# Stacking the real and imaginary state products of the SSM output into one full-height contraction, with the C scratch layout and state staging moved to match

A Trainium2 kernel in raw Bass, reviewed for correctness before it was run.

## The reference

~~~python
import math
import jax, jax.numpy as jnp
from jax import lax
import numpy as np
D_MODEL = 2048
BATCH = 1
SEQ = 512
DEPTH = 1
DEC_BATCH = 8
DEC_SEQ = 16
PAST_LEN = 128
CHUNK = 64
SSM_WIDTH = D_MODEL // 2
SSM_GROUP = 16
SSM_GROUPS = SSM_WIDTH // SSM_GROUP
SSM_STATE = 64
HEAD_DIM = 64
N_HEADS = (D_MODEL // 2) // HEAD_DIM
N_KV_HEADS = max(1, N_HEADS // 8)
GQA_GROUP = N_HEADS // N_KV_HEADS
ATTN_WIDTH = N_HEADS * HEAD_DIM
KV_WIDTH = N_KV_HEADS * HEAD_DIM
WINDOW = 128
BAND_CHUNKS = -(-WINDOW // CHUNK)
SCALE = HEAD_DIM ** -0.5
N_BUCKETS = 32
MAX_DISTANCE = 128
EPS = 1e-6
IN_WIDTH = 2 * SSM_WIDTH + 2 * ATTN_WIDTH + 2 * KV_WIDTH + 2 * D_MODEL
SPLITS = (SSM_WIDTH,
          2 * SSM_WIDTH,
          2 * SSM_WIDTH + ATTN_WIDTH,
          2 * SSM_WIDTH + ATTN_WIDTH + KV_WIDTH,
          2 * SSM_WIDTH + ATTN_WIDTH + 2 * KV_WIDTH,
          2 * SSM_WIDTH + 2 * ATTN_WIDTH + 2 * KV_WIDTH,
          2 * SSM_WIDTH + 2 * ATTN_WIDTH + 2 * KV_WIDTH + D_MODEL)
kernel_name = "hybrid_s5_swa_sink_stream_step"
def _rmsnorm(x, g):
    xf = x.astype(jnp.float32)
    y = xf * lax.rsqrt(jnp.mean(xf * xf, axis=-1, keepdims=True) + EPS) * g.astype(jnp.float32)
    return y.astype(x.dtype)
def _t5_bucket(rel):
    half = N_BUCKETS // 2
    n = -rel
    ret = jnp.where(n < 0, half, 0)
    n = jnp.abs(n)
    max_exact = half // 2
    nf = jnp.maximum(n, 1).astype(jnp.float32)
    large = max_exact + (jnp.log(nf / max_exact) / math.log(MAX_DISTANCE / max_exact)
                         * (half - max_exact)).astype(jnp.int32)
    large = jnp.minimum(large, half - 1)
    return ret + jnp.where(n < max_exact, n, large)
def _rel_bias(rel, table):
    b = table.astype(jnp.float32)[_t5_bucket(rel)]
    b = jnp.moveaxis(b, -1, 0)
    return b.reshape(N_KV_HEADS, GQA_GROUP, rel.shape[0], rel.shape[1])
def _sink_softmax(s, sinks):
    sk = sinks.astype(jnp.float32).reshape(N_KV_HEADS, GQA_GROUP, 1, 1)
    m = jnp.maximum(jnp.max(s, axis=-1, keepdims=True), sk)
    e = jnp.exp(s - m)
    return e / (jnp.sum(e, axis=-1, keepdims=True) + jnp.exp(sk - m))
def _mixer_inputs(x, norm_gain, w_in, q_gain, k_gain):
    B, L = x.shape[0], x.shape[1]
    h = _rmsnorm(x, norm_gain) @ w_in
    u, z_a, q, k, v, z_b, g_a, g_b = jnp.split(h, SPLITS, axis=-1)
    q = _rmsnorm(q.reshape(B, L, N_HEADS, HEAD_DIM), q_gain)
    k = _rmsnorm(k.reshape(B, L, N_KV_HEADS, HEAD_DIM), k_gain)
    v = v.reshape(B, L, N_KV_HEADS, HEAD_DIM)
    return u, z_a, q, k, v, z_b, g_a, g_b
def _discretize(a_re, a_im, log_dt, b_re, b_im):
    a_re = a_re.astype(jnp.float32)
    a_im = a_im.astype(jnp.float32)
    b_re = b_re.astype(jnp.float32)
    b_im = b_im.astype(jnp.float32)
    dt = jnp.exp(log_dt.astype(jnp.float32))[:, None]
    mag = jnp.exp(a_re * dt)
    ang = a_im * dt
    lam_re = mag * jnp.cos(ang)
    lam_im = mag * jnp.sin(ang)
    den = a_re * a_re + a_im * a_im
    cr = ((lam_re - 1.0) * a_re + lam_im * a_im) / den
    ci = (lam_im * a_re - (lam_re - 1.0) * a_im) / den
    bb_re = cr[..., None] * b_re - ci[..., None] * b_im
    bb_im = cr[..., None] * b_im + ci[..., None] * b_re
    return lam_re, lam_im, bb_re, bb_im
def _combine(e1, e2):
    a1r, a1i, b1r, b1i = e1
    a2r, a2i, b2r, b2i = e2
    return (a2r * a1r - a2i * a1i,
            a2r * a1i + a2i * a1r,
            a2r * b1r - a2i * b1i + b2r,
            a2r * b1i + a2i * b1r + b2i)
def _s5(u, h0_re, h0_im, lam_re, lam_im, bb_re, bb_im, c_re, c_im, d_skip):
    B, L = u.shape[0], u.shape[1]
    uf = u.astype(jnp.float32).reshape(B, L, SSM_GROUPS, SSM_GROUP)
    bu_re = jnp.einsum('blgc,gpc->blgp', uf, bb_re)
    bu_im = jnp.einsum('blgc,gpc->blgp', uf, bb_im)
    a_re = jnp.broadcast_to(lam_re, (1, L, SSM_GROUPS, SSM_STATE))
    a_im = jnp.broadcast_to(lam_im, (1, L, SSM_GROUPS, SSM_STATE))
    acum_re, acum_im, h_re, h_im = lax.associative_scan(_combine, (a_re, a_im, bu_re, bu_im), axis=1)
    if h0_re is not None:
        h0r = h0_re.astype(jnp.float32)[:, None]
        h0i = h0_im.astype(jnp.float32)[:, None]
        h_re, h_im = (h_re + acum_re * h0r - acum_im * h0i,
                      h_im + acum_re * h0i + acum_im * h0r)
    y = (jnp.einsum('blgp,gcp->blgc', h_re, c_re.astype(jnp.float32))
         - jnp.einsum('blgp,gcp->blgc', h_im, c_im.astype(jnp.float32)))
    y = y.reshape(B, L, SSM_WIDTH) + d_skip.astype(jnp.float32) * u.astype(jnp.float32)
    return y.astype(u.dtype), h_re[:, -1], h_im[:, -1]
def _band_attention(q, k, v, rel_table, sinks):
    B, L = q.shape[0], q.shape[1]
    nc = L // CHUNK
    span = (BAND_CHUNKS + 1) * CHUNK
    qb = q.reshape(B, nc, CHUNK, N_KV_HEADS, GQA_GROUP, HEAD_DIM)
    def band(t):
        tc = t.reshape(B, nc, CHUNK, N_KV_HEADS, HEAD_DIM)
        tp = jnp.concatenate([jnp.zeros((B, BAND_CHUNKS) + tc.shape[2:], t.dtype), tc], axis=1)
        return jnp.concatenate([tp[:, j:j + nc] for j in range(BAND_CHUNKS + 1)], axis=2)
    kb, vb = band(k), band(v)
    s = jnp.einsum('bnqhgd,bnshd->bnhgqs', qb, kb).astype(jnp.float32) * SCALE
    q_off = jnp.arange(CHUNK)
    s_off = jnp.arange(span)
    rel = s_off[None, :] - BAND_CHUNKS * CHUNK - q_off[:, None]
    s = s + _rel_bias(rel, rel_table)
    key_chunk = jnp.arange(nc)[:, None] - BAND_CHUNKS + s_off[None, :] // CHUNK
    s = jnp.where((key_chunk >= 0)[None, :, None, None, None, :], s, -jnp.inf)
    p = _sink_softmax(s, sinks)
    o = jnp.einsum('bnhgqs,bnshd->bnqhgd', p.astype(vb.dtype), vb)
    return o.reshape(B, L, ATTN_WIDTH)
def _cached_attention(q, k, v, cache_k, cache_v, rel_table, sinks):
    Bd, T = q.shape[0], q.shape[1]
    R = cache_k.shape[1]
    kk = jnp.concatenate([cache_k.astype(k.dtype), k], axis=1)
    vv = jnp.concatenate([cache_v.astype(v.dtype), v], axis=1)
    qg = q.reshape(Bd, T, N_KV_HEADS, GQA_GROUP, HEAD_DIM)
    s = jnp.einsum('bqhgd,bshd->bhgqs', qg, kk).astype(jnp.float32) * SCALE
    rel = jnp.arange(R + T)[None, :] - R - jnp.arange(T)[:, None]
    s = s + _rel_bias(rel, rel_table)
    p = _sink_softmax(s, sinks)
    o = jnp.einsum('bhgqs,bshd->bqhgd', p.astype(vv.dtype), vv)
    return o.reshape(Bd, T, ATTN_WIDTH)
def _merge(x, y_ssm, z_a, o_attn, z_b, g_a, g_b, w_glu, b_glu, w_out_a, w_out_b, w_o):
    g = jax.nn.gelu(y_ssm, approximate=False)
    br_a = g * jax.nn.sigmoid(g @ w_glu + b_glu) * jax.nn.silu(z_a)
    br_b = o_attn * jax.nn.silu(z_b)
    mixed = jax.nn.sigmoid(g_a) * (br_a @ w_out_a) + jax.nn.sigmoid(g_b) * (br_b @ w_out_b)
    return x + mixed @ w_o
def setup_inputs(seed: int = 0) -> dict:
    key = jax.random.key(seed)
    ks = jax.random.split(key, 26)
    f32 = jnp.float32
    n = lambda k, s: jax.random.normal(k, s, f32)
    rows = min(WINDOW, PAST_LEN)
    return {
        "x_prompt": n(ks[0], (BATCH, SEQ, D_MODEL)),
        "x_sample": n(ks[1], (DEC_BATCH, DEC_SEQ, D_MODEL)),
        "cache_k": n(ks[2], (DEPTH, DEC_BATCH, rows, N_KV_HEADS, HEAD_DIM)),
        "cache_v": n(ks[3], (DEPTH, DEC_BATCH, rows, N_KV_HEADS, HEAD_DIM)),
        "state_ssm_re": 0.5 * n(ks[4], (DEPTH, DEC_BATCH, SSM_GROUPS, SSM_STATE)),
        "state_ssm_im": 0.5 * n(ks[5], (DEPTH, DEC_BATCH, SSM_GROUPS, SSM_STATE)),
        "norm_gain": 1.0 + 0.01 * n(ks[6], (DEPTH, D_MODEL)),
        "w_in": n(ks[7], (DEPTH, D_MODEL, IN_WIDTH)) * D_MODEL ** -0.5,
        "ssm_a_re": -0.5 + 0.01 * n(ks[8], (DEPTH, SSM_GROUPS, SSM_STATE)),
        "ssm_a_im": math.pi * jnp.arange(SSM_STATE, dtype=f32) + 0.01 * n(ks[9], (DEPTH, SSM_GROUPS, SSM_STATE)),
        "ssm_log_dt": jax.random.uniform(ks[10], (DEPTH, SSM_GROUPS), f32, math.log(1e-3), math.log(1e-1)),
        "ssm_b_re": n(ks[11], (DEPTH, SSM_GROUPS, SSM_STATE, SSM_GROUP)) * (2 * SSM_GROUP) ** -0.5,
        "ssm_b_im": n(ks[12], (DEPTH, SSM_GROUPS, SSM_STATE, SSM_GROUP)) * (2 * SSM_GROUP) ** -0.5,
        "ssm_c_re": n(ks[13], (DEPTH, SSM_GROUPS, SSM_GROUP, SSM_STATE)) * SSM_STATE ** -0.5,
        "ssm_c_im": n(ks[14], (DEPTH, SSM_GROUPS, SSM_GROUP, SSM_STATE)) * SSM_STATE ** -0.5,
        "ssm_d": n(ks[15], (DEPTH, SSM_WIDTH)),
        "w_glu": n(ks[16], (DEPTH, SSM_WIDTH, SSM_WIDTH)) * SSM_WIDTH ** -0.5,
        "b_glu": 0.01 * n(ks[17], (DEPTH, SSM_WIDTH)),
        "q_gain": 1.0 + 0.01 * n(ks[18], (DEPTH, HEAD_DIM)),
        "k_gain": 1.0 + 0.01 * n(ks[19], (DEPTH, HEAD_DIM)),
        "attn_sinks": n(ks[20], (DEPTH, N_HEADS)),
        "rel_bias": 0.5 * n(ks[21], (N_BUCKETS, N_HEADS)),
        "w_out_a": n(ks[22], (DEPTH, SSM_WIDTH, D_MODEL)) * SSM_WIDTH ** -0.5,
        "w_out_b": n(ks[23], (DEPTH, ATTN_WIDTH, D_MODEL)) * ATTN_WIDTH ** -0.5,
        "w_o": n(ks[24], (DEPTH, D_MODEL, D_MODEL)) * D_MODEL ** -0.5,
    }
def reference(x_prompt, x_sample, cache_k, cache_v, state_ssm_re, state_ssm_im,
              norm_gain, w_in, ssm_a_re, ssm_a_im, ssm_log_dt, ssm_b_re, ssm_b_im,
              ssm_c_re, ssm_c_im, ssm_d, w_glu, b_glu, q_gain, k_gain, attn_sinks,
              rel_bias, w_out_a, w_out_b, w_o):
    y_p, y_s = x_prompt, x_sample
    p_re, p_im, p_k, p_v = [], [], [], []
    s_re, s_im, s_k, s_v = [], [], [], []
    for l in range(DEPTH):
        lam_re, lam_im, bb_re, bb_im = _discretize(ssm_a_re[l], ssm_a_im[l], ssm_log_dt[l],
                                                   ssm_b_re[l], ssm_b_im[l])
        u, z_a, q, k, v, z_b, g_a, g_b = _mixer_inputs(y_p, norm_gain[l], w_in[l], q_gain[l], k_gain[l])
        y_ssm, h_re, h_im = _s5(u, None, None, lam_re, lam_im, bb_re, bb_im,
                                ssm_c_re[l], ssm_c_im[l], ssm_d[l])
        o = _band_attention(q, k, v, rel_bias, attn_sinks[l])
        y_p = _merge(y_p, y_ssm, z_a, o, z_b, g_a, g_b, w_glu[l], b_glu[l], w_out_a[l], w_out_b[l], w_o[l])
        keep = min(WINDOW, k.shape[1])
        p_re.append(h_re)
        p_im.append(h_im)
        p_k.append(k[:, -keep:])
        p_v.append(v[:, -keep:])
        u, z_a, q, k, v, z_b, g_a, g_b = _mixer_inputs(y_s, norm_gain[l], w_in[l], q_gain[l], k_gain[l])
        y_ssm, h_re, h_im = _s5(u, state_ssm_re[l], state_ssm_im[l], lam_re, lam_im, bb_re, bb_im,
                                ssm_c_re[l], ssm_c_im[l], ssm_d[l])
        o = _cached_attention(q, k, v, cache_k[l], cache_v[l], rel_bias, attn_sinks[l])
        y_s = _merge(y_s, y_ssm, z_a, o, z_b, g_a, g_b, w_glu[l], b_glu[l], w_out_a[l], w_out_b[l], w_o[l])
        s_re.append(h_re)
        s_im.append(h_im)
        s_k.append(k)
        s_v.append(v)
    prompt_ssm_re = jnp.stack(p_re)
    prompt_ssm_im = jnp.stack(p_im)
    prompt_k = jnp.stack(p_k)
    prompt_v = jnp.stack(p_v)
    sample_ssm_re = jnp.stack(s_re)
    sample_ssm_im = jnp.stack(s_im)
    sample_k = jnp.stack(s_k)
    sample_v = jnp.stack(s_v)
    return (y_p, y_s, prompt_ssm_re, prompt_ssm_im, prompt_k, prompt_v,
            sample_ssm_re, sample_ssm_im, sample_k, sample_v)
_drawn_inputs = setup_inputs
def setup_inputs(seed=0):
    import zlib
    import numpy as np
    out = dict(_drawn_inputs(seed))
    spreads = {}
    factors = {'norm_gain': 5.43,
     'ssm_a_re': 16.326,
     'b_glu': 64.0,
     'q_gain': 8.0,
     'k_gain': 5.497,
     'attn_sinks': 64.0,
     'rel_bias': 3.012,
     'cache_k': 3.414,
     'cache_v': 8.0}
    for name, (base, spread) in spreads.items():
        noise = np.random.default_rng([zlib.crc32(name.encode()), seed]).standard_normal(out[name].shape)
        drawn = base * np.exp(spread * noise) if base else spread * noise
        out[name] = __import__('jax').numpy.asarray(drawn.astype(out[name].dtype))
    for name, factor in factors.items():
        out[name] = (out[name] * factor).astype(out[name].dtype)
    return out
~~~

## The kernel before

This version passed the check below.

Parts that the change does not touch are left out, as marked.

~~~python
from contextlib import ExitStack
import concourse.bass as bass
from concourse import mybir
F32 = mybir.dt.float32
F32R = mybir.dt.float32r
ALU = mybir.AluOpType
ACT = mybir.ActivationFunctionType
AX = mybir.AxisListType
ds = bass.ds
P = 128
D = 2048
KT = D // P
PROMPT, SB, ST = 512, 8, 16
TOK = PROMPT + SB * ST
HALF = TOK // 2
W = 1024
HT = W // P
GROUPS, CH, NS = 64, 16, 64
PAIRS = GROUPS // 2
STEP = 8
NCH = TOK // STEP
PCH = PROMPT // STEP
BLK = 8
HD, QC, BAND, PAD = 64, 64, 192, 128
SKEYS = PAD + ST
KVW = PAD + TOK
SCALE = HD ** -0.5
EPS = 1e-6
RELW = 256
MASK = -1e30
N_UNITS = 102
U_K, U_V, U_Q, U_Z, U_G, U_GLU, U_OUT, U_WO = 8, 9, 10, 18, 34, 66, 70, 86
TWO_PI = 6.283185307179586
ROUND = 12582912.0
PI_IN = 3.1415925
SBUF0 = 16512
BRB_AT = ((), (), (0, 1), (2, 3), (4, 5), (6, 7), (), ())
# ... lines 38 to 45 left out
    def loop(self, i, per):
        self.start = self.base + self.n
        self.base, self.n, self.per = self.start + i * per, 0, per
    def end(self, count):
        assert self.n == self.per, (self.n, self.per)
        self.base, self.n = self.start + self.per * count, 0
def build(nc, xT, gain, wts, cst, onehot, rel_tab, sinks, sinks_s, a_re, a_im, log_dt, b_re, b_im, c_re, c_im,
          dskip, states, bglu, qg, kg, ckT, cv,
          yT, h_prompt, h_sample, k_out, v_out):
    ctx = ExitStack()
    def dram(name, shape):
        return nc.dram_tensor(name, shape, F32, kind="Internal").ap()
    u_scr = dram("u_scr", (HT, P, TOK))
    q_scr = dram("q_scr", (16, HD, TOK))
    k_scr = dram("k_scr", (2, HD + 1, KVW))
    v_scr = dram("v_scr", (KVW, P))
    f_scr = dram("f_scr", (16, QC, RELW))
    b_scr = dram("b_scr", (P, PAIRS, 2, P))
    c_scr = dram("c_scr", (P, PAIRS, 2, P))
    m_scr = dram("m_scr", (GROUPS, CH, P))
    z_scr = dram("z_scr", (16, P, TOK))
    g_scr = dram("g_scr", (32, P, TOK))
    gel_scr = dram("gel_scr", (HT, 8, CH, STEP, NCH))
    o_scr = dram("o_scr", (HT, P, TOK))
    def at(name, off, shape, dt=F32):
        return nc.alloc_sbuf_tensor_at(name, shape, dt, offset=SBUF0 + 4 * off)
    X, M, R, T, E, S = 0, 20480, 30720, 43008, 48128, 50688
    x_hi = at("x_hi", X, [P, KT, TOK], F32R)
    x_lo = at("x_lo", X + 10240, [P, KT, TOK], F32R)
    g_hi = at("g_hi", X, [P, HT, TOK], F32R)
    g_lo = at("g_lo", X + 5120, [P, HT, TOK], F32R)
    bra_hi = at("bra_hi", X + 10240, [P, HT, TOK], F32R)
    bra_lo = at("bra_lo", X + 15360, [P, HT, TOK], F32R)
    za_in = at("za_in", X + 15360, [P, HT, TOK])
    mixed = at("mixed", X, [P, KT, TOK])
    mix_hi = at("mix_hi", X + 10240, [P, KT, TOK], F32R)
    mix_lo = at("mix_lo", M, [P, KT, TOK], F32R)
# ... lines 83 to 86 left out
    u_raw = [at(f"u_raw{i}", M + 640 * (14 + i), [P, TOK]) for i in range(2)]
    powers = at("powers", M, [P, BLK, 2, 2, (STEP + 1) * CH])
    bT = at("bT", M + 4608, [P, BLK, 2, P])
    kk = at("kk", M + 6656, [32, BLK, P])
    dI = at("dI", M + 7680, [32, BLK, CH])
    bdiag = at("bdiag", M + 7808, [P, BLK, 2, 2 * CH])
    pt1 = at("pt1", M + 8320, [P, BLK, 2, 2, CH])
    pt2 = at("pt2", M + 8832, [P, BLK, 2, 2, CH])
    U = at("U", M, [P, GROUPS, NCH])
    Bst = [at(f"Bst{i}", M + 5120 + 2048 * i, [P, BLK, 2, P]) for i in range(2)]
    H = at("H", M + 5120, [P, PAIRS, 2, NCH])
    rc1 = at("rc1", M, [P, PAIRS, 2])
    rc2 = at("rc2", M + 64, [P, PAIRS, 2])
    hs_in = at("hs_in", M + 256, [P, PAIRS, 2, SB])
    hs_t1 = at("hs_t1", M + 768, [P, PAIRS, 2, SB])
    hs_t2 = at("hs_t2", M + 1280, [P, PAIRS, 2, SB])
    biasS = at("biasS", M + 0, [P, 2, SKEYS])
    Kb = at("Kb", M + 288, [HD + 1, BAND])
    Vm = at("Vm", M + 480, [P, HD])
    Vt = at("Vt", M + 544, [HD, HD])
    PTm = at("PTm", M + 608, [P, 512])
    PTt = at("PTt", M + 1120, [HD, 512])
    Qs = at("Qs", M + 1632, [HD, 16, ST])
    Ks = at("Ks", M + 1888, [HD, 2, SKEYS])
    Vsm = at("Vsm", M + 2176, [P, P])
    Vst = at("Vst", M + 2304, [ST, P])
    Mst = at("Mst", M + 2432, [P, 8, P])
    Cst = at("Cst", M + 3456, [P, 4, 2, P])
    Ust = at("Ust", M + 4480, [P, 8, NCH])
    raw = [at(f"raw{i}", R + 2048 * i, [P, D]) for i in range(2)]
    w_hi = [at(f"w_hi{i}", R + 4096 + 4096 * i, [P, D], F32R) for i in range(2)]
    w_lo = [at(f"w_lo{i}", R + 6144 + 4096 * i, [P, D], F32R) for i in range(2)]
    sq = [at(f"sq{i}", T + 640 * i, [P, TOK]) for i in range(2)]
    ssum = at("ssum", T + 1280, [P, TOK])
    sp = {n: at(f"sp_{n}", T + 1920 + 32 * i, [P, PAIRS]) for i, n in enumerate(
        "are aim dt arg mag ang t k ks r rc rs sn cs den lr li nr cr ci x1 x2 p2r p2i p4r p4i y1 y2".split())}
    bre = at("bre", T + 2816, [P, PAIRS, CH])
    bim = at("bim", T + 3328, [P, PAIRS, CH])
    cre = at("cre", T + 3840, [P, PAIRS, CH])
    cim = at("cim", T + 4352, [P, PAIRS, CH])
    hot = at("hot", T + 4864, [32, RELW])
    V = at("V", T, [P, PAIRS, 2, NCH])
    bias = at("bias", T + 2560, [P, 8, BAND])
    Sb = at("Sb", T + 4096, [P, 4, BAND])
    Ob = at("Ob", T + 4864, [P, 256])
    G = [at(f"G{i}", (T, M + 5120)[i], [P, 4, TOK]) for i in range(2)]
    h_fin = at("h_fin", E + 1920, [P, PAIRS, 2])
    hs_fin = at("hs_fin", E + 1984, [P, PAIRS, 2, SB])
    zbt = [at(f"zbt{i}", E + 1280 + 256 * i, [P, (256, 256, P)[i]]) for i in range(3)]
    PTsm = at("PTsm", E + 2048 - 128, [P, 256])
    PTst = at("PTst", E + 2048 + 128, [ST, 256])
    Eb = [at(f"E{i}", E + 640 * i, [P, TOK]) for i in range(4)]
    rinv = at("rinv", S, [P, TOK])
    Qp = at("Qp", S + 640, [HD + 1, 8, QC])
    Hst = at("Hst", S + 1152, [P, 4, 2, NCH])
    ident = at("ident", S + 1792, [P, P])
    bones = at("bones", S + 1920, [P, P])
    lr8 = at("lr8", S + 2048, [P, PAIRS, 2])
    li8 = at("li8", S + 2112, [P, PAIRS, 2])
    small_at = S + 2176
    def small(name, shape):
        nonlocal small_at
        small_at += -(-shape[1] // 8) * 8
        return at(name, small_at - -(-shape[1] // 8) * 8, shape)
    gcol = small("gcol", [P, KT])
    bcol = small("bcol", [P, HT])
    qgc = small("qgc", [P, 1])
    kgc = small("kgc", [P, 1])
    sk = small("sk", [P, 8])
    nsk = small("nsk", [P, 8])
    skS = small("skS", [P, 2])
    nskS = small("nskS", [P, 2])
    mx = small("mx", [P, 4])
# ... lines 160 to 164 left out
    rec = small("rec", [P, 4])
    dsk = small("dsk", [32, PAIRS])
    tab = small("tab", [32, 16])
    diag = small("diag", [32, CH])
    mask_row = at("mask_row", E + 1280, [1, KVW])
    zeros = at("zeros", E + 2056, [P, P])
# ... lines 171 to 173 left out
    with ctx:
        def sem(name):
            return ctx.enter_context(nc.semaphore(name))
        ps = ctx.enter_context(nc.psum_tensor("ps", [P, 8, 512], F32))
# ... lines 178 to 195 left out
        bt_ready, bt_copied = sem("bt_ready"), sem("bt_copied")
        blk_stored, c_stored = sem("blk_stored"), sem("c_stored")
        u_stored = [sem(f"u_stored{p}") for p in range(2)]
        sq_done, norm_ready, normed = sem("sq_done"), sem("norm_ready"), sem("normed")
# ... lines 200 to 209 left out
        zb_loaded, o_loaded = [sem(f"zb_loaded{i}") for i in range(3)], [sem(f"o_loaded{i}") for i in range(2)]
        y_loaded, h_staged, y_done = sem("y_loaded"), sem("h_staged"), sem("y_done")
        gelu_done, gelu_stored = sem("gelu_done"), sem("gelu_stored")
        qk_loaded, vb_loaded, smp_loaded = sem("qk_loaded"), sem("vb_loaded"), sem("smp_loaded")
# ... lines 214 to 248 left out
        def _(spe):
# ... lines 250 to 269 left out
            for g2 in range(2):
                spe.dma_start(sp["dt"][64 * g2:64 * g2 + 64, :],
                              log_dt[g2:g2 + 1, :].broadcast_to([64, PAIRS])).then_inc(ssm_loaded, 16)
                spe.dma_start(sk[64 * g2:64 * g2 + 64, :], sinks[g2:g2 + 1, :].broadcast_to([64, 8])).then_inc(ssm_loaded, 16)
            for h in range(8):
                spe.dma_start(skS[16 * h:16 * h + 16, :], sinks_s[h:h + 1, :].broadcast_to([16, 2])).then_inc(ssm_loaded, 16)
# ... lines 276 to 311 left out
        def _(pe):
# ... lines 313 to 322 left out
            def product(outs, p, k0, nk, act_tiles, before=None):
# ... lines 324 to 327 left out
                return last
            def in_unit(n, p, before=None, whole=True):
                if whole:
                    pe.wait_ge(w_split, n + 1)
# ... lines 332 to 355 left out
            pe.wait_ge(small_loaded, SMALL * 16)
            nc.tensor.matmul(ps[0:16, 6, 0:RELW], tab[:], hot[:], start=True, stop=True).then_inc(rel_ready, 1)
            pe.wait_ge(ssum_done, 1)
            pe.wait_ge(prep, 5)
            sum_squares(ssum, 4, ones).then_inc(ss_ready, 1)
            def ssm_mats(i):
                pe.wait_ge(mats_ready, i + 1)
                for j in range(BLK):
                    for ri in range(2):
                        last = nc.tensor.matmul(ps[0:32, 4 + j // 4, (j % 4) * P:(j % 4 + 1) * P],
                                                bdiag[:, j, ri, :], powers[:, j, 0, ri, 0:P],
                                                start=(ri == 0), stop=(ri == 1))
                last.then_inc(kk_ready, 1)
                for half in range(2):
                    if half:
                        pe.wait_ge(kk_copied, i + 1)
                    for j in range(4):
                        for ri in range(2):
                            s = 2 * j + ri
                            last = nc.tensor.transpose(ps[:, (6, 4)[half] + s // 4, (s % 4) * P:(s % 4 + 1) * P],
                                                       powers[:, 4 * half + j, 1, ri, 0:P], ident[:])
                    last.then_inc(bt_ready, 1)
            in_unit(2, 0, parts_of_unit2, False)
            in_unit(3, 1)
            in_unit(4, 0)
# ... lines 381 to 393 left out
            def k_and_v(k):
                if k == 2:
# ... lines 396 to 399 left out
                    for j in range(5):
                        last = nc.tensor.transpose(ps[:, 6 + j // 4, (j % 4) * P:(j % 4 + 1) * P],
                                                   Eb[1][:, j * P:(j + 1) * P], ident[:])
                    last.then_inc(v_trans, 1)
# ... lines 404 to 424 left out
            for b in range(8):
                if b == 4:
                    in_unit(U_Z + 2, 0)
                if b % 2 == 0:
                    pe.wait_ge(bst_loaded[b // 2 % 2], 16 * (b // 4 + 1))
                if b >= 2:
                    pe.wait_ge(v_evac[b % 2], b // 2)
                for j in range(4):
                    for g2 in range(2):
                        for ri in range(2):
                            col = (2 * (j % 2) + ri) * NCH
                            last = nc.tensor.matmul(ps[64 * g2:64 * g2 + 64, 4 + 2 * (b % 2) + j // 2, col:col + NCH],
                                                    Bst[b // 2 % 2][:, 4 * (b % 2) + j, ri, 64 * g2:64 * g2 + 64],
                                                    U[:, 2 * (4 * b + j) + g2, :], start=True, stop=True)
                last.then_inc(v_ready, 1)
            in_unit(U_Z + 3, 1)
            with pe.Fori(2, 8) as i:
                for p in range(2):
                    in_unit(U_Z + 2 * i + p, p)
            def y_unit(c):
                pe.wait_ge(y_loaded, 272 * c + 272)
                pe.wait_ge(h_staged, c + 1)
                for g in range(8):
                    r = 64 * (g % 2)
                    out = ps[:, 6 + g % 2, (g // 2) * NCH:(g // 2 + 1) * NCH]
                    nc.tensor.matmul(out, Mst[:, g, :], Ust[:, g, :], start=True, stop=False)
                    for ri in range(2):
                        last = nc.tensor.matmul(out, Cst[r:r + 64, g // 2, ri, :], Hst[r:r + 64, g // 2, ri, :],
                                                start=False, stop=(ri == 1))
                last.then_inc(y_done, 1)
            def scores(c, kv):
                pe.wait_ge(qk_loaded, 64 * c + 32 * kv + 32)
                for j in range(4):
                    last = nc.tensor.matmul(ps[:, 4 + j // 2, (j % 2) * BAND:(j % 2 + 1) * BAND],
                                            Qp[:, 2 * j:2 * j + 2, :].rearrange("p a q -> p (a q)"), Kb[:],
                                            start=True, stop=True)
                last.then_inc(scored, 1)
            def turn():
                for j in range(4):
                    nc.tensor.transpose(ps[:, 6, j * P:(j + 1) * P], Sb[:, j, 0:P], ident[:])
                    last = nc.tensor.transpose(ps[0:64, 7, j * P:(j + 1) * P], Sb[:, j, P:BAND], ident[:])
                last.then_inc(turned, 1)
            def weigh(bank):
                for par in range(2):
                    out = ps[64 * par:64 * par + 64, bank, 0:256].rearrange("p (j q) -> p j q", j=4)
                    nc.tensor.matmul(out, Vm[:], PTm[:].rearrange("k (j a q) -> k j a q", j=4, a=2)[:, :, par, :],
                                     start=True, stop=False)
                    last = nc.tensor.matmul(out, Vt[:],
                                            PTt[:].rearrange("k (j a q) -> k j a q", j=4, a=2)[:, :, par, :],
                                            start=False, stop=True)
                last.then_inc(pv_done, 1)
            with pe.Fori(0, 8) as c:
# ... lines 477 to 493 left out
                for kv in range(2):
                    last = nc.tensor.matmul(ps[:, 5, kv * SKEYS:(kv + 1) * SKEYS],
                                            Qs[:, 8 * kv:8 * kv + 8, :].rearrange("p a q -> p (a q)"),
                                            Ks[:, kv, :], start=True, stop=True)
                last.then_inc(scored, 1)
                in_unit(n + 3, 1)
# ... lines 500 to 502 left out
                for kv in range(2):
                    nc.tensor.transpose(ps[:, 6, kv * P:(kv + 1) * P], smp[:, kv * SKEYS:kv * SKEYS + P], ident[:])
                    last = nc.tensor.transpose(ps[0:ST, 7, kv * P:(kv + 1) * P],
                                               smp[:, kv * SKEYS + P:(kv + 1) * SKEYS], ident[:])
                last.then_inc(turned, 1)
# ... lines 508 to 511 left out
                for kv in range(2):
                    for par in range(2):
                        out = ps[64 * par:64 * par + 64, 4, kv * 64:kv * 64 + 64].rearrange("p (j q) -> p j q", j=4)
                        nc.tensor.matmul(out, Vsm[:, 64 * kv:64 * kv + 64],
                                         PTsm[:, kv * P:(kv + 1) * P].rearrange("k (j a q) -> k j a q", j=4, a=2)[:, :, par, :],
                                         start=True, stop=False)
                        last = nc.tensor.matmul(out, Vst[:, 64 * kv:64 * kv + 64],
                                                PTst[:, kv * P:(kv + 1) * P].rearrange("k (j a q) -> k j a q", j=4, a=2)[:, :, par, :],
                                                start=False, stop=True)
                last.then_inc(pv_done, 1)
            def glu_unit(n, p, first=False):
                pe.wait_ge(w_split, n + 1)
                pe.wait_ge(acc_free, n - 1)
# ... lines 525 to 528 left out
                product(acc4(p, 1), p, HT, HT, g_tiles).then_inc(proj_done, 1)
            glu_unit(U_GLU, 0, True)
            pe.wait_ge(o_copied, 24)
            glu_unit(U_GLU + 1, 1)
            glu_unit(U_GLU + 2, 0)
            glu_unit(U_GLU + 3, 1)
            def out_unit(n, p, first=False):
                pe.wait_ge(w_split, n + 1)
                pe.wait_ge(acc_free, n - 1)
# ... lines 538 to 541 left out
                product(acc4(p, 1), p, HT, HT, bra_tiles, ready).then_inc(proj_done, 1)
            out_unit(U_OUT, 0, True)
            out_unit(U_OUT + 1, 1)
            with pe.Fori(1, 8) as i:
# ... lines 546 to 557 left out
        def _(act):
# ... lines 559 to 562 left out
            def hi(n, p, k):
                act.wait_ge(w_loaded[p], 16 * k + 16 * p - 16)
                act.wait_ge(proj_done, n - 1)
                A(w_hi[p][:], raw[p][:], ACT.Copy).then_inc(w_hi_done, 1)
            load(gcol[:], gain, small_loaded)
            load(tab[:], rel_tab, small_loaded)
            load(hot[:], onehot, small_loaded)
            def hi_part2(q):
# ... lines 571 to 573 left out
                else:
                    act.wait_ge(proj_done, 1)
                A(w_hi[0][:, quarter(q)], raw[0][:, quarter(q)], ACT.Copy).then_inc(part_hi if q < 3 else w_hi_done, 1)
            act.wait_ge(small_loaded, SMALL * 16)
            for k in range(KT):
                if k % 4 == 0:
                    q = k // 4
                    for p in range(2):
                        act.wait_ge(part_loaded[2 * q + p], 16)
                        A(w_hi[p][:, quarter(q)], raw[p][:, quarter(q)], ACT.Copy).then_inc(part_hi if q < 3 else w_hi_done, 1)
                if k >= KT - 2:
                    hi_part2(k - KT + 2)
                act.wait_ge(x_loaded[k], 16)
                A(x_hi[:, k, :], x_raw[:, k, :], ACT.Copy, scale=gcol[:, k:k + 1]).then_inc(x_hi_done, 1)
                if k == 0:
                    A(ssum[:], x_raw[:, 0, :], ACT.Square).then_inc(x_sq, 1)
# ... lines 590 to 597 left out
            for p in range(2):
                act.wait_ge(proj_done, p + 1)
                A(halves(u_raw[p][:]), acc(p), ACT.Copy).then_inc(acc_free, 1)
            def root(var, count):
                act.wait_ge(var_ready, count + 1)
# ... lines 603 to 605 left out
            act.wait_ge(proj_done, 2)
            A(w_hi[1][:], raw[1][:], ACT.Copy).then_inc(w_hi_done, 1)
            act.wait_ge(rel_ready, 1)
            A(fsb[:], ps[0:16, 6, 0:RELW], ACT.Copy).then_inc(rel_copied, 1)
            act.wait_ge(rel_copied, 1)
            load(f_scr, fsb[:].unsqueeze(1).broadcast_to([16, QC, RELW]), f_stored)
            act.wait_ge(prep, 5)
            for kv in range(2):
                load(k_scr[kv, 0:HD, 0:PAD], zeros[0:HD, :], pads_stored)
                load(k_scr[kv, HD:HD + 1, :], mask_row[:], pads_stored)
            load(v_scr[0:PAD, :], zeros[:], pads_stored)
            def store_u(n, p, i):
                hi(n + 2, p, i + 1)
                act.wait_ge(acc_free, n + 1)
                act.dma_start(u_scr[ds(n, 1)].rearrange("a p n -> (a p) n"), Eb[p][:]).then_inc(u_stored[p], 16)
            def store_c(i):
                act.wait_ge(mats_ready, i + 1)
                for r in range(2):
                    act.dma_start(c_scr[:, ds(BLK * i, BLK), r],
                                  powers[:, :, 0, r, CH:(STEP + 1) * CH]).then_inc(c_stored, 16)
            def ssm_evac(i):
                store_c(i)
                if i:
                    act.wait_ge(blk_stored, 48 * i)
                act.wait_ge(kk_ready, i + 1)
                A(kk[:], ps[0:32, 4:6, :].rearrange("p b (j n) -> p (b j) n", j=4), ACT.Copy).then_inc(kk_copied, 1)
                for half in range(2):
                    act.wait_ge(bt_ready, 2 * i + half + 1)
                    b0 = (6, 4)[half]
                    dst = bT[:, 4 * half:4 * half + 4].rearrange("p (b j) r n -> p b j r n", b=2)
                    src = ps[:, b0:b0 + 2, :].rearrange("p b (j r n) -> p b j r n", j=2, r=2)
                    A(dst[:, :, :, 0], src[:, :, :, 0], ACT.Copy)
                    A(dst[:, :, :, 1], src[:, :, :, 1], ACT.Copy, scale=-1.0).then_inc(bt_copied, 1)
            def ssm_store(i):
                act.wait_ge(bt_copied, 2 * i + 2)
                act.dma_start(b_scr[:, ds(BLK * i, BLK)], bT[:]).then_inc(blk_stored, 16)
                act.wait_ge(kk_sum, i + 1)
                for g2 in range(2):
                    act.dma_start(m_scr.rearrange("(j a) c n -> a c j n", a=2)[g2][:, ds(BLK * i, BLK)],
                                  kk[16 * g2:16 * g2 + 16]).then_inc(blk_stored, 16)
            for p in range(2):
                act.wait_ge(u_first, p + 1)
# ... lines 648 to 675 left out
            act.wait_ge(v_trans, 1)
            A(vN[:].rearrange("p j n -> p (j n)")[:, 0:512], ps[:, 6, :], ACT.Copy).then_inc(v_copied, 1)
            A(vN[:, 4, :], ps[:, 7, 0:P], ACT.Copy).then_inc(v_copied, 1)
            act.wait_ge(v_copied, 2)
            load(v_scr[PAD:KVW, :].rearrange("(j p) n -> p j n", p=P), vN[:], v_stored)
# ... lines 681 to 690 left out
            def square_q(i, p):
                act.wait_ge(acc_free, U_Q + 2 * i + p + 1)
                A(Eb[2 + p][:], Eb[p][:], ACT.Square).then_inc(sq_done, 1)
            for p in range(2):
                square_q(0, p)
            ssm_store(3)
            def finish_q(i):
                root(Eb[2], 2 * i + 2)
                store_q(i, 0)
                root(Eb[3], 2 * i + 3)
                hi(U_Q + 2 * i + 4, 0, U_Q // 2 + i + 2)
                store_q(i, 1)
            def squares_q(i):
                square_q(i, 0)
                hi(U_Q + 2 * i + 3, 1, U_Q // 2 + i + 1)
                square_q(i, 1)
            finish_q(0)
            act.wait_ge(blk_stored, 48 * 4)
            act.wait_ge(c_stored, 32 * 4)
            for p in range(2):
                act.wait_ge(u_stored[p], 64)
            for s in range(STEP):
                load(U[16 * (7 - s):16 * (8 - s)], u_scr.rearrange("t (g c) (s k) -> s c (t g) k", g=8, s=STEP)[s], u_loaded)
            for b in range(2):
                load(Bst[b][:], b_scr[:, BLK * b:BLK * b + BLK], bst_loaded[b])
            squares_q(1)
            with act.Fori(2, 4) as i:
                finish_q(i - 1)
                squares_q(i)
            finish_q(3)
            def gate(func, scr, n, idx, p, i, split=True):
                if split:
                    hi(n + 2, p, i + 1)
                act.wait_ge(acc_free, n + 1)
                A(Eb[p][:], Eb[p][:], func).then_inc(gated, 1)
                act.wait_ge(gated, idx + 1)
                act.dma_start(scr, Eb[p][:]).then_inc(z_stored[p], 16)
            def gate_z(i, p, split=True):
                gate(ACT.Silu, z_scr[ds(2 * i + p, 1)].rearrange("a p n -> (a p) n"), U_Z + 2 * i + p, 2 * i + p, p,
                     U_Z // 2 + i, split)
            gate_z(0, 0, False)
            gate_z(0, 1)
            for b in range(8):
                if b == 4:
                    gate_z(1, 0)
                act.wait_ge(v_ready, b + 1)
                if b % 2 == 0:
                    A(V_part(b), V_psum(b), ACT.Copy).then_inc(v_evac[0], 1)
                if b in (1, 3):
                    load(Bst[b // 2][:], b_scr[:, BLK * (b // 2 + 2):BLK * (b // 2 + 3)], bst_loaded[b // 2])
            load(hs_in[:], states, states_loaded)
            gate_z(1, 1)
            def load_y(c):
                for s in range(STEP):
                    r = 16 * (7 - s)
                    load(Mst[r:r + 16, :, 16 * s:P], m_scr[ds(8 * c, 8), :, 0:P - 16 * s].rearrange("g c n -> c g n"),
                         y_loaded)
                    load(Ust[r:r + 16], u_scr[ds(c, 1), :, NCH * s:NCH * s + NCH].rearrange("t (g c) k -> c (t g) k", g=8),
                         y_loaded)
                load(Cst[:], c_scr[:, ds(4 * c, 4)], y_loaded)
            def stage_h(c):
                A(Hst[:].rearrange("p j r n -> p (j r n)"),
                  H[:].rearrange("p j r n -> p (j r n)")[:, ds(640 * c, 640)], ACT.Copy).then_inc(h_staged, 1)
            def load_qk(c, kv):
                load(Qp[0:HD], q_scr[8 * kv:8 * kv + 8, :, ds(QC * c, QC)].rearrange("h d n -> d h n"), qk_loaded)
                load(Kb[:], k_scr[kv, :, ds(QC * c, BAND)], qk_loaded)
            act.wait_ge(m_zeroed, 1)
            load_y(0)
            with act.Fori(2, 7) as i:
                for p in range(2):
                    gate_z(i, p)
            act.wait_ge(scan_done, 1)
            stage_h(0)
            for p in range(2):
                act.wait_ge(q_stored[p], 64)
            act.wait_ge(kv_stored, 64)
            act.wait_ge(v_stored, 16)
            load_qk(0, 0)
            flat = f_scr.rearrange("h q w -> h (q w)")
            for g2 in range(2):
                load(bias[64 * g2:64 * g2 + 64], skew(flat.rearrange("(j a) n -> a j n", a=2)[g2], QC, BAND), bias_loaded)
            for h in range(8):
                load(biasS[16 * h:16 * h + 16], skew(flat.rearrange("(k h) n -> h k n", k=2)[h], ST, SKEYS), bias_loaded)
# ... lines 774 to 798 left out
            def g_body(c, last):
# ... lines 800 to 806 left out
                load(Vst[:], v_scr[ds(PAD + PROMPT + ST * c, ST), :], smp_loaded)
                act.wait_ge(o_copied, 3 * c)
                for kv in range(2):
                    load_zb(c, kv)
                load(zbt[2][:].rearrange("p (j q) -> p j q", j=8),
                     z_scr[8:16, :, ds(PROMPT + ST * c, ST)].rearrange("j p q -> p j q"), zb_loaded[2])
                gate_g(c, 0)
                act.wait_ge(y_done, c + 1)
                A(Ust[:].rearrange("p (g b) k -> p b g k", b=2),
                  ps[:, 6:8, 0:4 * NCH].rearrange("p b (g k) -> p b g k", g=4), ACT.Gelu).then_inc(gelu_done, 1)
                act.wait_ge(gelu_done, c + 1)
                for t in range(STEP):
                    act.dma_start(gel_scr[ds(c, 1), :, :, t, :].rearrange("a g c k -> c (a g) k"),
                                  Ust[16 * t:16 * t + 16]).then_inc(gelu_stored, 16)
                act.wait_ge(scored, 3 * c + 1)
                load_qk(c, 1)
                exps(c, 0, 4, BAND)
                if last:
                    act.wait_ge(h_staged, 8)
                    act.wait_ge(gelu_stored, 128 * 7)
                    for t in range(HT - 1):
                        load_gel(t)
                gate_g(c, 1)
                exps(c, 1, 4, BAND)
                act.wait_ge(pv_done, 3 * c + 1)
                load_v(c, 1)
                act.wait_ge(o_copied, 3 * c + 1)
                act.dma_start(o_scr[0:4, :, ds(QC * c, QC)].rearrange("j p q -> p j q"),
                              Ob[:].rearrange("p (j q) -> p j q", j=4)).then_inc(o_stored, 16)
                gate_g(c, 2)
                if last:
                    act.wait_ge(gelu_stored, 128 * 8)
                    load_gel(HT - 1)
                    exps(c, 2, 2, SKEYS)
                    act.wait_ge(gel_loaded, 16 * HT)
                    act.wait_ge(proj_done, U_GLU)
                    load(za_in[:], z_scr[0:8].rearrange("t p n -> p t n"), za_loaded)
                    for t in range(HT):
                        A(g_hi[:, t, :].rearrange("p (k s) -> p s k", s=STEP),
                          G_t[t].rearrange("p (s k) -> p s k", s=STEP), ACT.Copy).then_inc(g_hi_done, 1)
                else:
                    exps(c, 2, 2, SKEYS)
# ... lines 849 to 860 left out
            with act.Fori(0, 7) as c:
                g_body(c, False)
            g_body(7, True)
            act.wait_ge(o_stored, 16 * 24)
            for k in range(2):
                load(o_in[k][:], o_scr[4 * k:4 * k + 4].rearrange("t p n -> p t n"), o_loaded[k])
            for n in range(4):
# ... lines 868 to 877 left out
                for m in (2 * n, 2 * n + 1):
                    for t in BRB_AT[m]:
                        act.wait_ge(o_loaded[t // 4], 16)
                        A(brb_hi[:, t, :], o_t[t], ACT.Copy).then_inc(brb_hi_done, 1)
                    act.wait_ge(bra_done, m + 1)
                    A(bra_hi[:, m, :], Eb[m % 2][:], ACT.Copy).then_inc(bra_hi_done, 1)
            def load_gates(m, p):
                act.dma_start(Eb[p][:], g_scr[ds(m, 1)].rearrange("a p n -> (a p) n")).then_inc(gate_loaded[p], 16)
# ... lines 886 to 901 left out
            for t in range(KT):
                act.wait_ge(mix_done, t + 1)
                A(mix_hi[:, t, :], mixed[:, t, :], ACT.Copy).then_inc(mix_hi_done, 1)
                if t == KT - 1:
                    for p in range(2):
# ... lines 907 to 921 left out
        def _(dve):
# ... lines 923 to 959 left out
            def mats(i):
# ... lines 961 to 986 left out
                for k in range(STEP):
# ... lines 988 to 992 left out
                    ins = v.tensor_tensor(nxt[:, :, :, 1], pt1[:, :, :, 1], pt2[:, :, :, 0], ALU.subtract)
                    if k < STEP - 1:
                        st.inc(ins)
                        st.wait()
                    else:
                        ins.then_inc(mats_ready, 1)
            def skip_term(i):
                tt(dI[:], diag[:].unsqueeze(1).broadcast_to([32, BLK, CH]), dsk[:, ds(BLK * i, BLK)].unsqueeze(2).to_broadcast([32, BLK, CH]), ALU.mult)
                dve.wait_ge(kk_copied, i + 1)
                st.wait()
                v.tensor_tensor(kk[:, :, 0:CH], kk[:, :, 0:CH], dI[:], ALU.add).then_inc(kk_sum, 1)
            def scale_u(p, src):
                return v.tensor_tensor(Eb[p][:].rearrange("q (s h k) -> q h k s", s=STEP, h=2),
                                       src.rearrange("q h (k s) -> q h k s", s=STEP),
                                       rinv[:].rearrange("q (h k s) -> q h k s", h=2, s=STEP), ALU.mult)
            def evac_u(n, p, i):
                dve.wait_ge(proj_done, n + 1)
# ... lines 1010 to 1064 left out
                tt(s["x1"], s[a], s[a], ALU.mult)
                tt(s["x2"], s[ai], s[ai], ALU.mult)
                tt(s["y1"], s[a], s[ai], ALU.mult)
                st.wait()
                if b:
                    tt(s[b], s["x1"], s["x2"], ALU.subtract)
                    ts(s[b[:-1] + "i"], s["y1"], 2.0, None, ALU.mult)
                else:
                    for r in range(2):
                        tt(lr8[:, :, r], s["x1"], s["x2"], ALU.subtract)
                        ts(li8[:, :, r], s["y1"], (2.0, -2.0)[r], None, ALU.mult)
                st.wait()
            ts(nsk[:], sk[:], -1.0, None, ALU.mult)
            ts(nskS[:], skS[:], -1.0, None, ALU.mult)
            st.inc(v.memset(bdiag[:], 0.0))
            st.wait()
            def block_free(i):
                dve.wait_ge(bt_ready, 2 * i)
                dve.wait_ge(c_stored, 32 * i)
            for p in range(2):
                evac_u(2 + p, p, 1)
            for i in range(2, 4):
                if i > 2:
                    block_free(i - 2)
                mats(i - 2)
                for p in range(2):
                    evac_u(2 * i + p, p, i)
                skip_term(i - 2)
            block_free(2)
            mats(2)
            def evac(n, p, wait=None):
                dve.wait_ge(proj_done, n + 1)
                if wait is not None:
                    wait()
                v.tensor_tensor(halves(Eb[p][:]), acc(p), halves(rinv[:]), ALU.mult).then_inc(acc_free, 1)
            def norm_var(count, p):
                dve.wait_ge(norm_ready, count + 1)
# ... lines 1102 to 1176 left out
            st.inc(v.tensor_copy(even, flat2(hs_in)))
            lr_b = lr8[:].rearrange("p j r -> p (j r)").unsqueeze(2).to_broadcast([P, 2 * PAIRS, SB])
            for e, src, dst in ((0, hs_in, None), (1, hs_fin, hs_fin)):
                tt(flat2(hs_t1), flat2(src), lr_b, ALU.mult)
# ... lines 1181 to 1308 left out
SMALL = 3
SSM = 13 + 4 + 8
def kernel(**inputs):
# ... lines 1312 to 1332 left out
    cst[2, :, 0:CH] = np.tile(np.eye(CH), (8, 1))
# ... lines 1334 to 1356 left out
    for name, t in data.items():
        arrays["in_" + name] = np.ascontiguousarray(t)
        args[name] = nc.dram_tensor("in_" + name, arrays["in_" + name].shape, F32, kind="ExternalInput").ap()
    for name, shape in outs.items():
        args[name] = nc.dram_tensor("out_" + name, shape, F32, kind="ExternalOutput").ap()
# ... lines 1362 to 1375 left out
~~~

## The change

The SSM output step used two 64-row matmuls per group, one for the real part of the state and one for the imaginary part. The new version puts both parts on the partition axis, so each group needs a single 128-row matmul after the intra-chunk product. To feed it, `c_scr` is stored as (part, state, group, column), so one DMA fills the stacked `Cst`. The states are moved from `H` into the stacked `Hst` by four DMAs, two of them partition-shifting, instead of a ScalarE copy.

~~~diff
--- before.py
+++ after.py
@@ -60,9 +60,9 @@
     k_scr = dram("k_scr", (2, HD + 1, KVW))
     v_scr = dram("v_scr", (KVW, P))
     f_scr = dram("f_scr", (16, QC, RELW))
     b_scr = dram("b_scr", (P, PAIRS, 2, P))
-    c_scr = dram("c_scr", (P, PAIRS, 2, P))
+    c_scr = dram("c_scr", (2, NS, GROUPS, P))
     m_scr = dram("m_scr", (GROUPS, CH, P))
     z_scr = dram("z_scr", (16, P, TOK))
     g_scr = dram("g_scr", (32, P, TOK))
     gel_scr = dram("gel_scr", (HT, 8, CH, STEP, NCH))
@@ -110,9 +110,9 @@
     Ks = at("Ks", M + 1888, [HD, 2, SKEYS])
     Vsm = at("Vsm", M + 2176, [P, P])
     Vst = at("Vst", M + 2304, [ST, P])
     Mst = at("Mst", M + 2432, [P, 8, P])
-    Cst = at("Cst", M + 3456, [P, 4, 2, P])
+    Cst = at("Cst", M + 3456, [P, 8, P])
     Ust = at("Ust", M + 4480, [P, 8, NCH])
     raw = [at(f"raw{i}", R + 2048 * i, [P, D]) for i in range(2)]
     w_hi = [at(f"w_hi{i}", R + 4096 + 4096 * i, [P, D], F32R) for i in range(2)]
     w_lo = [at(f"w_lo{i}", R + 6144 + 4096 * i, [P, D], F32R) for i in range(2)]
@@ -137,9 +137,9 @@
     PTst = at("PTst", E + 2048 + 128, [ST, 256])
     Eb = [at(f"E{i}", E + 640 * i, [P, TOK]) for i in range(4)]
     rinv = at("rinv", S, [P, TOK])
     Qp = at("Qp", S + 640, [HD + 1, 8, QC])
-    Hst = at("Hst", S + 1152, [P, 4, 2, NCH])
+    Hst = at("Hst", S + 1152, [P, 8, NCH])
     ident = at("ident", S + 1792, [P, P])
     bones = at("bones", S + 1920, [P, P])
     lr8 = at("lr8", S + 2048, [P, PAIRS, 2])
     li8 = at("li8", S + 2112, [P, PAIRS, 2])
@@ -442,16 +442,13 @@
                 for p in range(2):
                     in_unit(U_Z + 2 * i + p, p)
             def y_unit(c):
                 pe.wait_ge(y_loaded, 272 * c + 272)
-                pe.wait_ge(h_staged, c + 1)
+                pe.wait_ge(h_staged, 64 * c + 64)
                 for g in range(8):
-                    r = 64 * (g % 2)
                     out = ps[:, 6 + g % 2, (g // 2) * NCH:(g // 2 + 1) * NCH]
                     nc.tensor.matmul(out, Mst[:, g, :], Ust[:, g, :], start=True, stop=False)
-                    for ri in range(2):
-                        last = nc.tensor.matmul(out, Cst[r:r + 64, g // 2, ri, :], Hst[r:r + 64, g // 2, ri, :],
-                                                start=False, stop=(ri == 1))
+                    last = nc.tensor.matmul(out, Cst[:, g, :], Hst[:, g, :], start=False, stop=True)
                 last.then_inc(y_done, 1)
             def scores(c, kv):
                 pe.wait_ge(qk_loaded, 64 * c + 32 * kv + 32)
                 for j in range(4):
@@ -620,10 +617,11 @@
                 act.dma_start(u_scr[ds(n, 1)].rearrange("a p n -> (a p) n"), Eb[p][:]).then_inc(u_stored[p], 16)
             def store_c(i):
                 act.wait_ge(mats_ready, i + 1)
                 for r in range(2):
-                    act.dma_start(c_scr[:, ds(BLK * i, BLK), r],
-                                  powers[:, :, 0, r, CH:(STEP + 1) * CH]).then_inc(c_stored, 16)
+                    for g2 in range(2):
+                        act.dma_start(c_scr[r].rearrange("p (j a) n -> a p j n", a=2)[g2][:, ds(BLK * i, BLK)],
+                                      powers[64 * g2:64 * g2 + 64, :, 0, r, CH:(STEP + 1) * CH]).then_inc(c_stored, 16)
             def ssm_evac(i):
                 store_c(i)
                 if i:
                     act.wait_ge(blk_stored, 48 * i)
@@ -705,9 +703,9 @@
                 hi(U_Q + 2 * i + 3, 1, U_Q // 2 + i + 1)
                 square_q(i, 1)
             finish_q(0)
             act.wait_ge(blk_stored, 48 * 4)
-            act.wait_ge(c_stored, 32 * 4)
+            act.wait_ge(c_stored, 64 * 4)
             for p in range(2):
                 act.wait_ge(u_stored[p], 64)
             for s in range(STEP):
                 load(U[16 * (7 - s):16 * (8 - s)], u_scr.rearrange("t (g c) (s k) -> s c (t g) k", g=8, s=STEP)[s], u_loaded)
@@ -746,12 +744,13 @@
                     load(Mst[r:r + 16, :, 16 * s:P], m_scr[ds(8 * c, 8), :, 0:P - 16 * s].rearrange("g c n -> c g n"),
                          y_loaded)
                     load(Ust[r:r + 16], u_scr[ds(c, 1), :, NCH * s:NCH * s + NCH].rearrange("t (g c) k -> c (t g) k", g=8),
                          y_loaded)
-                load(Cst[:], c_scr[:, ds(4 * c, 4)], y_loaded)
+                load(Cst[:], c_scr.rearrange("r p g n -> (r p) g n")[:, ds(8 * c, 8)], y_loaded)
             def stage_h(c):
-                A(Hst[:].rearrange("p j r n -> p (j r n)"),
-                  H[:].rearrange("p j r n -> p (j r n)")[:, ds(640 * c, 640)], ACT.Copy).then_inc(h_staged, 1)
+                for r in range(2):
+                    for g2 in range(2):
+                        load(Hst[64 * r:64 * r + 64, g2::2], H[64 * g2:64 * g2 + 64, ds(4 * c, 4), r, :], h_staged)
             def load_qk(c, kv):
                 load(Qp[0:HD], q_scr[8 * kv:8 * kv + 8, :, ds(QC * c, QC)].rearrange("h d n -> d h n"), qk_loaded)
                 load(Kb[:], k_scr[kv, :, ds(QC * c, BAND)], qk_loaded)
             act.wait_ge(m_zeroed, 1)
@@ -821,9 +820,9 @@
                 act.wait_ge(scored, 3 * c + 1)
                 load_qk(c, 1)
                 exps(c, 0, 4, BAND)
                 if last:
-                    act.wait_ge(h_staged, 8)
+                    act.wait_ge(h_staged, 64 * 8)
                     act.wait_ge(gelu_stored, 128 * 7)
                     for t in range(HT - 1):
                         load_gel(t)
                 gate_g(c, 1)
@@ -1079,9 +1078,9 @@
             st.inc(v.memset(bdiag[:], 0.0))
             st.wait()
             def block_free(i):
                 dve.wait_ge(bt_ready, 2 * i)
-                dve.wait_ge(c_stored, 32 * i)
+                dve.wait_ge(c_stored, 64 * i)
             for p in range(2):
                 evac_u(2 + p, p, 1)
             for i in range(2, 4):
                 if i > 2:
~~~

## The check

The check is the build for the chip, then a run in the instruction-level simulator with its race detector on. The run must end, and the outputs must be finite and agree with the reference within bounds. The ways it can end:

A. it passes
B. a data race: two accesses to the same memory (SBUF, PSUM or DRAM) that nothing orders, a PSUM bank conflict among them
C. a semaphore race: a wait that different increments can meet, or an increment or clear that is not ordered with a wait and can change what the wait sees
D. deadlock or hang: instructions wait on each other for ever, whether the build finds the cycle, the simulator stops, or the run times out
E. NaN or inf turns up in an output or on the way
F. wrong values: finite, but they differ from the reference by more than the check allows
G. a read of memory that was never written or still holds another tile's data, or an access out of bounds
H. the build refuses the kernel: no space, an operand or instruction that the hardware rules do not allow, or a check of the builder such as low-precision accumulation
I. the chip stops the program with an error

## The review, before the run

The highest risk is `stage_h`, which changes from a ScalarE copy to DMAs. A DMA finishes after its issue, so every party that relied on ScalarE order must now rely on `h_staged`.

**`h_staged` counts.** `stage_h` issues 2 × 2 loads of 16 each, so 64 per chunk and 512 over eight chunks. PE waits for `64 * c + 64`, and the last body waits for `64 * 8`. The first wait is met only when all four DMAs of chunk 0 have landed. Chunk c+1 cannot pre-fill the count of chunk c if it is issued after `act.wait_ge(y_done, c + 1)`. The old copy needed that same position, because PE was still reading `Hst`. The call for c+1 is in an omitted part.

**Reads of `H`.** DVE writes it, and `act.wait_ge(scan_done, 1)` precedes `stage_h(0)` and all later calls on the issuing queue. The first visible overwrite is `G[1]` at M+5120, filled by `load_gel`. That now follows `h_staged` ≥ 512, when every staging read has completed.

**Writes of `Hst`.** The tile is [P, 8, 80], 640 words at S+1152, ending at `ident` as before. For each r, `g2::2` selects blocks {0,2,4,6} or {1,3,5,7}, so the concurrent DMAs are disjoint and together cover all 128 × 640 words. Earlier ScalarE work on aliased bytes would be ordered by the chain through `v_evac` and `scan_done`.

**Index match.** `H[64*g2 + p, j, r]` holds group 2j+g2, since the state matmul reads `U[:, 2 * (4 * b + j) + g2, :]`. It lands at `Hst[64*r + p, 2*jl + g2]`. `store_c` sends `powers[64*g2 + p, j, 0, r]` to `c_scr[r, p, 2j+g2]`, which is loaded at `Cst[64*r + p, g]`. Contracting over (r, p) gives the same two terms as before. Any sign carried in `powers` is untouched.

**Shapes.** `CH:(STEP + 1) * CH` is 128 columns, so both sides of `store_c` are [64, 8, 128]. `"r p g n -> (r p) g n"` merges contiguous dimensions, and the slice of 8 groups matches `Cst` [P, 8, P]. Staging is [64, 4, 80] on both sides with contiguous 320-byte runs. Partition steps appear only in dim 0.

**`c_stored` counts.** Four DMAs make 64 per block. `block_free` waits `64 * i`, and the reuse of the region by `U` waits `64 * 4`. Block i+1 cannot add early, because `store_c(i)` waits for `mats_ready`, and that follows `block_free`. The four blocks fill 64 groups, so no word of `c_scr` is read unwritten.

**`y_loaded`.** There is still one `Cst` load, so 8 × 2 × 16 + 16 = 272 per chunk holds. `Cst` stays 1024 words and ends where `Ust` begins.

**PSUM.** The Trainium skill's PSUM page says an opening matmul clears the written-bits of its whole bank over the quadrants it writes. Each group here runs start then stop before the next group in its bank opens, so no open partial sum is lost. Banks 6 and 7 and `y_done` are used as before.

**Numerics.** All operands remain fp32. Only the order of summation changes.

**Deadlock.** `stage_h(0)` depends on the scan and on the work queued before it on ScalarE. PE consumes it before ScalarE needs `y_done`. No new cycle appears.

**Least trusted place.** The line `load(Hst[64 * r:64 * r + 64, g2::2], H[64 * g2:64 * g2 + 64, ds(4 * c, 4), r, :], h_staged)` deserves the least trust. It needs a stepped slice starting at 1 to count four elements, and a DMA whose SBUF source offset comes from a loop register. The other loop-indexed DMAs in view have the register on the DRAM side. Nothing in the notes forbids it, and the pattern is plain. A leftover wait on the old counts in omitted code is the other remaining doubt; every visible wait was rescaled.

Chances: A 82%, B 5%, C 3%, D 1%, E 1%, F 2%, G 1%, H 4%, I 1%.

Forecast: A

## The result

The version passed the check.

## Which parts matter

Each of these was run through the same check:

- the change without its part at lines 446 to 453 (from `pe.wait_ge(h_staged, c + 1)`) of the kernel before: was refused by the build ("IndexError: too many indices for AP: access pattern is 3-dimensional, but 4 were indexed /   line 1364, in kernel: build(nc, **args) /   line 311, in build: @block.tensor")
- the change without its part at lines 624 to 709 (from `act.dma_start(c_scr[:, ds(BLK * i, BLK), r],`) of the kernel before: was refused by the build ("AssertionError: in_.size() = 131072, out.size() = 2048 in_.shape = (128, 8, 128), out.shape = (2, 8, 128) /   line 554, in build: @block.scalar /   line 658, in _: ssm_evac(i - 2)")
- the change without its part at lines 825 to 1083 (from `act.wait_ge(h_staged, 8)`) of the kernel before: failed with a semaphore race ("SemaphoreRace: DVE (I-5892) waits for semaphore $161 c_stored >= 32, which can be met by Activation (I-4591) (incremented it to 16), Activation (I-4592) (incremented it to 32) and also by Activation (I-4593) (incremented it to 48), Activation (I-4594) (incremented it to 64): on hardware the wait may pass after either.")

## Why

The version passed, so the build accepted every new access pattern, the race detector found nothing unordered, and the values agreed. Three runs with a part left out show which parts the rest depends on.

**`c_stored`, shown by a run.** `store_c(i)` now issues four DMAs of 16 per block, 64 in all, where it issued two. `block_free` must wait for the whole set before DVE overwrites `powers`, hence `dve.wait_ge(c_stored, 64 * i)`. In the loop, `block_free(i - 2)` runs at i = 3 as `block_free(1)`.

With the old line that wait was 32, and the run ended in a semaphore race. The detector named the pair of increments reaching 32 and, against it, the pair reaching 64. Half of a block's count does not say which stores are done, so `mats(1)` could have rewritten `powers` under a store still reading it. The Trainium skill's DMA: Bandwidth & Descriptors page gives the same rule: DMAs in flight on one semaphore can fill a count that another of them is expected to bring.

In the full change the four stores sum to exactly 64. Block 1 cannot add early, because `store_c` waits for `mats_ready`, which `mats(1)` raises only after `block_free(1)`.

That left-out part also held `act.wait_ge(h_staged, 64 * 8)`. The run stopped at `c_stored` and says nothing about this line.

**`h_staged`, by reading.** `stage_h` issues four DMAs, so 64 per chunk, and PE waits for `64 * c + 64`, the full set. Had PE kept `c + 1`, the first increments could have met it while part of `Hst` was not yet staged. No run tests this alone, because the run without the `y_unit` part stopped earlier, at the build.

**`H` against `load_gel`, by reading.** `G[1]` covers M+5120 to M+7680. `H` starts at M+5120 with 640 words per chunk, so the overlap is chunks 0 to 3. In `g_body(7, True)`, `act.wait_ge(y_done, c + 1)` comes before `load_gel`. The eighth `y_done` comes from a `y_unit` that had already waited for `h_staged` of 512. The `64 * 8` wait therefore asks for nothing that is not already ordered.

**Layout, partly shown.** `Hst[64*r + p, g]` and `Cst[64*r + p, g]` agree on part, state and group, so one 128-row contraction sums the same two products. The old `y_unit` against the new shapes was refused, since `Cst` now has three dimensions. The old `store_c` against the new `c_scr` was refused because the sizes 131072 and 2048 differ. Shape checks thus caught these two half-made moves.

They would not catch a slip that keeps the shapes, such as `g2` exchanged on one side only. Each state would then meet its neighbour group's C, giving finite wrong values (not run).

**PSUM.** In each bank a group opens with `start=True` on the `Mst` product and closes with `stop=True` on the stacked product before the next group opens there. No partial sum is pending when the bank's written-bits are cleared.

**Not settled.** The later calls of `stage_h`, the definition of `load` and the remaining `block_free` call are not printed. That a later chunk's DMAs start only after PE has read `Hst` is inferred from the pass. No run leaves out the staging DMAs or the `Cst` load alone.

## On a chip

No run on a chip is shown, so speed and the low bits of the reordered fp32 sum remain open there. The ordering read from the code rests on waits for each set's full count, and it does not assume that DMAs finish in the order of issue.

## The review in hindsight

The forecast was right. The step that decided it was recounting both semaphores from the number of DMAs: "Four DMAs make 64 per block" and "64 per chunk and 512 over eight chunks", each matched against every visible wait.

The run with the old `c_stored` wait shows that this count carries the change. The review's remaining doubt, "A leftover wait on the old counts", names exactly that kind of failure.

One step is right but names a wait that the code does not need there. The review closes the reuse of `H` with "That now follows `h_staged` ≥ 512". It does, but `act.wait_ge(y_done, c + 1)` in the same trip already implies it, and `G[1]` overlaps only the first four chunks of `H`. The conclusion stands, though that wait is not the only one that protects the buffer.

The line it trusted least, with `g2::2` on the destination and `ds(4 * c, 4)` on the SBUF source, was accepted by the build and gave correct values.

## What to carry to other kernels

When one transfer is split into several on the same semaphore, recount every wait on it, on every engine. The run with one part's waits left at the old counts built, but failed as a semaphore race. After a layout change, do not rely on the build alone: it refused the two half-made moves whose shapes no longer fitted, but it accepted the stale counts.
